# A change to a kernel

A Trainium2 kernel in raw Bass. Each change is traced through the code before it is run; then its result is given, and at the end why.

## The inputs

From the reference program:

~~~python
D_MODEL = 1024
BATCH = 1
SEQ = 512
DEPTH = 1
N_BRANCH = 3
MIX_W = D_MODEL // 2
RWKV_HEAD = 64
RWKV_HEADS = MIX_W // RWKV_HEAD
RWKV_DECAY_RANK = 64
RWKV_A_RANK = 64
RWKV_G_RANK = 128
RWKV_GN_EPS = RWKV_HEAD * 1e-5
S5_GROUP = 16
S5_GROUPS = MIX_W // S5_GROUP
S5_STATE = 64
GLA_HEADS = 4
GLA_DV = MIX_W // GLA_HEADS
GLA_DK = GLA_DV // 2
GLA_GATE_RANK = 16
GLA_GATE_NORM = 16.0
GLA_CHUNK = 64
N_MEM = 256
XA_HEADS = 4
XA_HEAD = D_MODEL // XA_HEADS
D_FF = 2816
CONV_W = 3
NORM_EPS = 1e-6
RWKV_SIZES = (MIX_W, MIX_W, MIX_W, RWKV_DECAY_RANK, RWKV_A_RANK, RWKV_G_RANK)
RWKV_COLS = 3 * MIX_W + RWKV_DECAY_RANK + RWKV_A_RANK + RWKV_G_RANK
S5_COLS = MIX_W
GLA_SIZES = (GLA_HEADS * GLA_DK, GLA_HEADS * GLA_DK, MIX_W, GLA_GATE_RANK, MIX_W)
GLA_COLS = 2 * GLA_HEADS * GLA_DK + 2 * MIX_W + GLA_GATE_RANK
GATE_COLS = N_BRANCH * D_MODEL
IN_SIZES = (RWKV_COLS, S5_COLS, GLA_COLS, GATE_COLS)
N_IN = RWKV_COLS + S5_COLS + GLA_COLS + GATE_COLS
DEPTH_2 = 2
def setup_inputs(seed=0):
    out = dict(first_inputs(seed))
    for name, value in second_inputs(seed + 1).items():
        if name != "x":
            out[name + "_2"] = value
    return out
def setup_inputs(seed=0):
    import zlib
    import numpy as np
    out = dict(_drawn_inputs(seed))
    spreads = {}
    factors = {'rw_w_up': 3.807,
     'rw_a0': 4.933,
     'rw_k_k': 8.0,
     'rw_k_a': 8.0,
     'rw_ln_w': 8.0,
     'rw_ln_b': 8.0,
     's5_a_re': 64.0,
     's5_a_im': 40.856,
     's5_b_re': 58.808,
     's5_b_im': 57.624,
     's5_c_re': 58.96,
     's5_c_im': 57.256,
     's5_log_step': 42.312,
     's5_b_glu': 8.0,
     'gla_norm': 8.0,
     'norm_mem': 8.0,
     'norm_xattn': 8.0,
     'norm_ffn': 3.951,
     'ffn_conv_b': 3.916,
     'ctx_2': 4.053,
     'norm_mix_w_2': 3.673,
     'attn_q_norm_2': 8.0,
     'attn_k_norm_2': 8.0,
     'hgrn_out_norm_2': 6.91,
     'norm_ffn_w_2': 3.218}
    for name, (base, spread) in spreads.items():
        noise = np.random.default_rng([zlib.crc32(name.encode()), seed]).standard_normal(out[name].shape)
        drawn = base * np.exp(spread * noise) if base else spread * noise
        out[name] = __import__('jax').numpy.asarray(drawn.astype(out[name].dtype))
    for name, factor in factors.items():
        out[name] = (out[name] * factor).astype(out[name].dtype)
    return out
~~~

## The kernel

This version passes the check below. Parts that the changes do not touch are left out, as marked.

~~~python
import itertools
import math
from contextlib import ExitStack, contextmanager
import numpy as np
import concourse.bass as bass
from concourse import mybir
from concourse.alu_op_type import AluOpType as ALU
F32 = mybir.dt.float32
F32R = mybir.dt.float32r
ACT = mybir.ActivationFunctionType
AX = mybir.AxisListType
P = 128
# ... lines 13 to 62 left out
        self.sem, self.base = sem, 0
    def at(self, k, i=None, per=0):
        return self.base + k if i is None else i * per + (self.base + k)
# ... lines 66 to 69 left out
        self.eng, self.sem, self.n, self.i, self.per = eng, count.sem, count.base, None, 0
# ... lines 71 to 183 left out
class Split:
# ... lines 185 to 188 left out
    def at(self, t, cols, rows=slice(0, P)):
        c = slice(cols.start - self.first, cols.stop - self.first)
        return self.hi[rows, t, c], self.lo[rows, t, c]
    def operand(self, cols):
        return lambda kk: self.at(kk, cols)
def low_part(e, out, x, hi):
    e.eng.tensor_tensor(out, x, hi.bitcast(F32), ALU.subtract).then_inc(e.sem, e.tick())
# ... lines 196 to 207 left out
        before = sum(1 for x in lay.owner[:n % lay.per_slot + 1] if x == name) + (n // lay.per_slot) * len(mine)
        return lay.k.emptied[name].sem, self.value(lay.k.emptied[name].base, len(mine), before)
class Layer:
    def __init__(self, k, section, nslots, tiles, nparts, on, split=False):
# ... lines 212 to 259 left out
    def __init__(self, name, src, width, bank, part=0, scale=None, wait=None):
        self.name, self.src, self.width, self.bank = name, src, width, bank
        self.part, self.scale, self.wait = part, scale, wait
# ... lines 263 to 265 left out
class Normed:
# ... lines 267 to 269 left out
        self.shift, self.on, self.part, self.eps, self.behind = shift, on, part, eps, behind
        self.root, self.scaled = root, scaled
        self.split = isinstance(dst(0), tuple)
    def place(self, k, stack):
# ... lines 274 to 278 left out
        self.rooted, self.made, self.rounded, self.ready = (k.count(f"{self.name}_{x}") for x in (
            "rooted", "scaled", "rounded", "normed"))
# ... lines 281 to 291 left out
    def by_scalar_rounding(self, e, t):
# ... lines 293 to 300 left out
        e.eng.sem_inc(self.rounded.sem, 1)
    def by_scaler(self, e, first_weights=None):
# ... lines 303 to 320 left out
        for t in range(DT + 1):
# ... lines 322 to 326 left out
            if t:
                hi, lo = self.dst(t - 1)
                x = self.scaled[(t - 1) % 2]
                eng.wait_ge(self.rounded.sem, self.rounded.at(t))
                if self.shift is None:
                    low_part(e, lo, x, hi)
                elif self.on == "vector":
                    eng.scalar_tensor_tensor(lo, x, self.shift(t - 1), hi.bitcast(F32), ALU.add, ALU.subtract).then_inc(e.sem, e.tick())
# ... lines 335 to 349 left out
def linear(k, section, parts, evac, nslots=None, kt=DT, tiles=4, on="vector", per=1, beside=None, more=None,
           weights_move=False, keep_free=0, sums=(), norms=(), fetch=None, low_on="vector",
           aside=None, then=None):
    on = [on] * tiles if isinstance(on, str) else on
# ... lines 354 to 360 left out
    rounded, ready = k.count("weights_rounded"), k.count("weights_split")
# ... lines 362 to 372 left out
    with ExitStack() as stack:
# ... lines 374 to 397 left out
        def high(e, place):
            s, i, j = place
            if pieces > 1 and i is None and s == j == 0:
# ... lines 401 to 405 left out
                e.eng.sem_inc(rounded.sem, 1)
# ... lines 407 to 415 left out
            e.eng.sem_inc(rounded.sem, 1)
# ... lines 417 to 419 left out
        def low(e, place):
            s, i, j = place
            b = (s * tiles + j) % 2
            e.eng.wait_ge(rounded.sem, made(rounded, place))
# ... lines 424 to 426 left out
        with k.stage() as (block, ends):
# ... lines 428 to 451 left out
            def _(pe):
                for s, i in lay.walk(lambda: pe.Fori(0, lay.rounds)):
                    parity = (lay.g0 + s) % 2 if split else lay.wait_slot(pe, s, i)
                    for j, part, at_ in lay.accumulators(s, i):
# ... lines 456 to 458 left out
                        if split and part == 0:
# ... lines 460 to 462 left out
                            elif not in_pieces:
                                pe.wait_ge(rounded.sem, made(rounded, (s, i, j)))
# ... lines 465 to 561 left out
def first_block(k, inputs_loaded):
    s = k.arena1
    X = k.X
    k.H = H = Split(k, "normed", L, s, first=CTX)
# ... lines 566 to 624 left out
        ends.update(squared=DT, squares_added=1, squares_summed=1, prepared=1)
# ... lines 626 to 669 left out
def at(buf, t, a=None, b=None):
    a = 0 if a is None else a
    b = buf.shape[2] if b is None else b
    if isinstance(t, int):
        return buf[:, t, a:b]
    return buf[:, bass.ds(t, 1), a:b].rearrange("p a n -> p (a n)")
# ... lines 676 to 712 left out
def rwkv_inputs(k, PR, A, G, KK, LD, GKD, CW, Y, norm_of):
# ... lines 714 to 719 left out
    with ExitStack() as s:
# ... lines 721 to 787 left out
        def by_vector(e, n):
# ... lines 789 to 794 left out
            if 7 <= n < 7 + MT:
# ... lines 796 to 802 left out
                v.tensor_tensor(LD[:, t, :], PR[:, 12 + t, :], LD[:, t, :], ALU.subtract).then_inc(e.sem, e.tick())
# ... lines 804 to 829 left out
def rwkv_chunks(k, PR, B, KK, LX, Y, CW):
# ... lines 831 to 852 left out
    with ExitStack() as s:
# ... lines 854 to 878 left out
        with k.stage() as (block, ends):
# ... lines 880 to 1024 left out
            def _(v):
# ... lines 1026 to 1044 left out
                for i in range(NCK + 1):
                    j, x, y = i - 1, i % 2, (i - 1) % 2
                    prep, state = i < NCK, j >= 0
                    if prep:
# ... lines 1049 to 1052 left out
                        tt(INV[x][:], mask("id64"), N[:], ALU.subtract).then_inc(e.sem, e.tick())
# ... lines 1054 to 1083 left out
                    if prep:
# ... lines 1085 to 1091 left out
                        tt(INV[x][:], INV[x][:], half(3, 0), ALU.subtract).then_inc(e.sem, e.tick())
# ... lines 1093 to 1099 left out
                        tt(INV[x][:], INV[x][:], half(3, 0), ALU.subtract).then_inc(e.sem, e.tick())
# ... lines 1101 to 1186 left out
        S = k.sb("s5_gate", [P, MT, L], s)
# ... lines 1188 to 1198 left out
def s5_states(k, U, Y, s):
# ... lines 1200 to 1215 left out
    with k.stage() as (block, ends):
# ... lines 1217 to 1235 left out
        def _(v):
# ... lines 1237 to 1247 left out
            v.tensor_scalar(w["t1"], w["tau"], RMID, RMID, ALU.add, ALU.subtract).then_inc(e.sem, e.tick())
            v.wait_ge(e.sem, e.now())
            t(w["tau"], w["tau"], w["t1"], ALU.subtract).then_inc(e.sem, e.tick())
# ... lines 1251 to 1271 left out
            for out, x, y, op in (("fre", re, im, ALU.add), ("fim", im, re, ALU.subtract)):
# ... lines 1273 to 1285 left out
        ends.update(small_weights_loaded=48, squashed=2, operands_ready=1)
# ... lines 1287 to 1290 left out
    with k.stage() as (block, ends):
        @block.gpsimd
        def _(g):
            e = k.engine(g, "gpsimd_steps", ends)
            for i in range(ST):
# ... lines 1296 to 1299 left out
                g.tensor_tensor(a, a, RND[:, i % 2], ALU.subtract).then_inc(e.sem, e.tick())
# ... lines 1301 to 1354 left out
        def _(v):
# ... lines 1356 to 1365 left out
            t(SC[:, 0], part[:, 0], SCN[:, 0], ALU.subtract).then_inc(e.sem, e.tick())
            t(SCN[:, 0], SCN[:, 0], part[:, 0], ALU.subtract).then_inc(e.sem, e.tick())
            v.scalar_tensor_tensor(SCN[:, 1], SCN[:, 1], -1.0, part[:, 1], ALU.mult, ALU.subtract).then_inc(e.sem, e.tick())
            v.wait_ge(e.sem, e.now())
            v.sem_inc(folded.sem, 1)
            for i in range(ST):
# ... lines 1372 to 1382 left out
                t(IN[:, 1, :], IN[:, 1, :], TMP[:, 1, :], ALU.subtract).then_inc(e.sem, e.tick())
# ... lines 1384 to 1400 left out
        ends.update(turns_ready=ST, angles_ready=ST, tables_ready=ST, drive_used=ST, products_ready=ST, operands_ready=ST,
                    exps_ready=ST, exps_used=MT, products_taken=1)
def gla(k, Y, GKD):
# ... lines 1404 to 1408 left out
    with ExitStack() as s:
# ... lines 1410 to 1473 left out
        def by_vector(e, n):
# ... lines 1475 to 1494 left out
            if n == 4:
                v.tensor_tensor(chunks(KL), last.rearrange("p t (c n) -> p t c n", n=1).to_broadcast([P, 2, NCK, C]),
                                chunks(GB[:]), ALU.subtract).then_inc(e.sem, e.tick())
# ... lines 1498 to 1618 left out
        ends.update(gla_updates_made=NCK // 2, gla_states_ready=NCK - 1, gla_outputs_made=4, gla_squares_ready=4,
                    gla_squares_summed=4, gla_roots_ready=4)
def cross_attention(k):
    X = k.X
    context_loaded = k.count("context_loaded")
    with ExitStack() as s0:
        H = Split(k, "normed", L, s0, first=CTX)
        with ExitStack() as s:
# ... lines 1627 to 1649 left out
            for h in range(4):
                jobs.append(Job(q=[Q[:, 2 * h + d, :] for d in range(2)], k=[KT[:, 2 * h + d, :] for d in range(2)],
                                keys=MEM, queries=L,
# ... lines 1653 to 1661 left out
class Job:
    def __init__(self, q, k, keys, queries, v, out):
        self.q, self.k, self.keys, self.queries, self.v, self.out = q, k, keys, queries, v, out
def attention(k, jobs, scale):
    units = [(j, qt) for j, job in enumerate(jobs) for qt in range(job.queries // P)]
    last_of = {}
    for u, (j, qt) in enumerate(units):
        last_of[j] = u
    n_units = len(units)
    kmax = max(j.keys for j in jobs)
    qmax = max(j.queries for j in jobs)
# ... lines 1673 to 1676 left out
    scored, maxed, exped, normed, turned, kept_s, kept_v, made, taken = (k.count(x) for x in (
        "scores_ready", "maximum_ready", "exps_ready", "probs_ready", "probs_turned", "turned_kept_scalar",
        "turned_kept_vector", "products_ready", "products_taken"))
    with ExitStack() as s:
# ... lines 1681 to 1683 left out
        parted = k.count("output_parted")
        MX, NM, SM, RS = (k.sb("at_" + x, [P, 2], s) for x in ("max", "bias", "sum", "inverse"))
        with k.stage() as (block, ends):
            def finished(u):
                return units[u][0] if 0 <= u < n_units and last_of[units[u][0]] == u else None
            @block.tensor
            def _(pe):
                def score(u):
                    j, qt = units[u]
# ... lines 1693 to 1702 left out
                def turn(u):
                    job = jobs[units[u][0]]
                    pe.wait_ge(normed.sem, normed.at(u + 1))
# ... lines 1706 to 1712 left out
                def product(j):
# ... lines 1714 to 1717 left out
                    for o in range(len(job.out)):
# ... lines 1719 to 1723 left out
                        ps = k.PS[6 + n % 2][base:base + r.hi.shape[0], 0:job.queries]
                        for c in range(job.keys // P):
                            mm = pe.matmul(ps, job.v[o](c), PT[:, j % 2, c, 0:job.queries], start=(c == 0),
# ... lines 1727 to 1730 left out
                for u in range(n_units + 2):
                    if u + 2 < n_units:
# ... lines 1733 to 1735 left out
                    if u < n_units:
                        turn(u)
            @block.vector
            def _(v):
                e = k.engine(v, "vector_steps", ends)
                def maximum(u):
                    job = jobs[units[u][0]]
# ... lines 1743 to 1752 left out
                def out(j):
                    job = jobs[j]
                    for o in range(len(job.out)):
# ... lines 1756 to 1759 left out
                        ps = k.PS[6 + n % 2][base:base + r.hi.shape[0], 0:job.queries]
                        if n >= 2:
                            v.wait_ge(parted.sem, parted.at(n - 1))
                        v.tensor_copy(OS[base:base + r.hi.shape[0], n % 2, 0:job.queries], ps).then_inc(e.sem, e.tick())
                        v.wait_ge(e.sem, e.now())
                        v.sem_inc(taken.sem, 1)
                def normalise(u):
                    x = slice(u % 2, u % 2 + 1)
                    probs = PB[:, u % 2, 0:jobs[units[u][0]].keys]
# ... lines 1769 to 1771 left out
                    v.tensor_scalar(probs, probs, RS[:, x], None, ALU.mult).then_inc(normed.sem, 1)
                def keep(u):
                    j, qt = units[u]
# ... lines 1775 to 1781 left out
                for u in range(n_units + 3):
                    if u + 1 < n_units:
                        maximum(u + 1)
                    if u < n_units:
                        normalise(u)
                    if 1 <= u <= n_units:
# ... lines 1788 to 1792 left out
            def _(g):
                e = k.engine(g, "gpsimd_steps", ends)
                for n, (j, o) in enumerate(outs):
                    r = jobs[j].out[o]
                    base = r.partition_start
                    x = OS[base:base + r.hi.shape[0], n % 2, 0:jobs[j].queries]
# ... lines 1799 to 1803 left out
                    g.sem_inc(parted.sem, 1)
                ends["gpsimd_steps"] = e.n - k.pool_steps.base
            @block.scalar
            def _(a):
                e = k.engine(a, "scalar_steps", ends)
                def exponentials(u):
                    job = jobs[units[u][0]]
# ... lines 1811 to 1819 left out
                def keep(u):
                    j, qt = units[u]
# ... lines 1822 to 1829 left out
                for u in range(n_units + 1):
                    if u >= 1:
                        keep(u - 1)
                    if u + 1 < n_units:
                        exponentials(u + 1)
                ends["scalar_steps"] = e.n - k.act_steps.base
            ends.update(output_parted=len(outs), scores_ready=n_units, maximum_ready=n_units, exps_ready=n_units, probs_ready=n_units,
                        probs_turned=n_units, turned_kept_scalar=n_units, turned_kept_vector=n_units,
                        products_ready=len(outs), products_taken=len(outs))
def conv_ffn(k):
    X = k.X
    squashed = k.count("squashed")
    with ExitStack() as s:
        U = Split(k, "ffn_hidden", L, s, first=CTX, tiles=FT)
        with ExitStack() as s1:
            H = Split(k, "normed", L, s1, first=CTX)
# ... lines 1846 to 1884 left out
def second_block(k):
# ... lines 1886 to 1906 left out
    def swiglu_latent(up, down, layer):
        with ExitStack() as s1:
            U = Split(k, "ffn_hidden", L, s1, first=CTX, tiles=FT)
            with ExitStack() as s2:
                H = Split(k, "normed", L, s2, first=CTX)
# ... lines 1912 to 1947 left out
    with ExitStack() as s1:
        H = Split(k, "normed", T, s1)
# ... lines 1950 to 1958 left out
    with ExitStack() as s1:
        OH = k.sb("hgrn_out", [P, DT, L], s1)
        with ExitStack() as s2:
            H = Split(k, "normed", T, s2)
# ... lines 1963 to 1975 left out
        both = [H.operand(LAT), H.operand(CTX_)]
# ... lines 1977 to 1994 left out
QUERIES_AHEAD = 4
def pair_attention(k, Q, KH, KL, V, H, scale):
    pairs = [(t, LAT, T) for t in range(DT)] + [(t, CTX_, CTX) for t in range(DT)]
    groups = [(j, qt) for j, (t, cols, keys) in enumerate(pairs) for qt in range((cols.stop - cols.start) // P)]
    units = [(g, p) for g in range(len(groups)) for p in range(2)]
    last_group = {}
    for g, (j, qt) in enumerate(groups):
        last_group[j] = g
    n_units, n_groups, n_pairs = len(units), len(groups), len(pairs)
    scored, maxed, exped, inverted, normed, turned, kept_s, kept_v, multiplied, high_taken, low_taken = (
        k.count(x) for x in ("scores_ready", "maximum_ready", "exps_ready", "sums_inverted", "probs_ready", "probs_turned",
                             "turned_kept_scalar", "turned_kept_vector", "group_multiplied",
                             "output_high_taken", "products_taken"))
    rounded, parted = k.count("queries_rounded"), k.count("queries_parted")
    with ExitStack() as s:
        QS = k.sb("pa_queries", [P, 2 * QUERIES_AHEAD, P], s, F32R)
        PB = k.sb("pa_probs", [P, 3, T], s)
        PT = k.sb("pa_turned", [P, 2, 2, T // P, P], s)
        MX, NM, SM, RS = (k.sb("pa_" + x, [P, 4], s) for x in ("max", "bias", "sum", "inverse"))
        flat = k.BANKS[:].rearrange("p b n -> p (b n)")
        def of(u):
            g, p = units[u]
            j, qt = groups[g]
            t, cols, keys = pairs[j]
            return g, p, j, qt, t, cols, keys
        def queries(u):
            g, p, j, qt, t, cols, keys = of(u)
            return Q[rows(p), t, cols.start + qt * P:cols.start + qt * P + P]
        def split_at(keys):
            n = keys // P
            return n, (n * 2 + 2) // 3 if n > 2 else 1
        def rows(p):
            return slice(64 * p, 64 * p + 64)
        with k.stage() as (block, ends):
            @block.tensor
            def _(pe):
                def score(u):
                    g, p, j, qt, t, cols, keys = of(u)
                    pe.wait_ge(parted.sem, parted.at(u + 1))
                    if u >= 2:
                        pe.wait_ge(exped.sem, exped.at(u - 1))
                    b, kv = 2 * (u % 2), 2 * (t // 4) + p
                    q = QS[:, u % (2 * QUERIES_AHEAD), :]
                    for c in range(0, keys, 512):
                        w = min(512, keys - c)
                        pe.matmul(k.PS[b + c // 512][:, 0:w], q, KH[:, kv, c:c + w], start=True, stop=False)
                        mm = pe.matmul(k.PS[b + c // 512][:, 0:w], q, KL[:, kv, c:c + w], start=False, stop=True)
                    mm.then_inc(scored.sem, 1)
                def turn(u):
                    keys = of(u)[6]
                    n, a = split_at(keys)
                    pe.wait_ge(normed.sem, normed.at(u + 1))
                    if u:
                        pe.wait_ge(kept_s.sem, kept_s.at(u))
                        pe.wait_ge(kept_v.sem, kept_v.at(u))
                    for c in range(n):
                        x = c if c < a else c - a
                        mm = pe.transpose(k.PS[4 + (c >= a)][:, x * P:x * P + P],
                                          PB[:, u % 3, c * P:c * P + P], k.const("ident"))
                    mm.then_inc(turned.sem, 1)
                def multiply(g):
                    j, qt = groups[g]
                    t, cols, keys = pairs[j]
                    pe.wait_ge(kept_s.sem, kept_s.at(2 * g + 2))
                    pe.wait_ge(kept_v.sem, kept_v.at(2 * g + 2))
                    if qt == 0 and j >= 2:
                        pe.wait_ge(high_taken.sem, high_taken.at(j - 1))
                        pe.wait_ge(low_taken.sem, low_taken.at(j - 1))
                    n = keys // P
                    for c in range(n):
                        for p in range(2):
                            kv = 2 * (t // 4) + p
                            mm = pe.matmul(k.PS[6 + j % 2][rows(p), qt * P:qt * P + P], V[:, c, 64 * kv:64 * kv + 64],
                                           PT[:, g % 2, p, c, :], start=(c == 0), stop=(c == n - 1))
                    mm.then_inc(multiplied.sem, 1)
                score(0)
                score(1)
                for u in range(n_units + 3):
                    if u + 2 < n_units:
                        score(u + 2)
                    if u % 2 == 1 and u >= 3 and (u - 3) // 2 < n_groups:
                        multiply((u - 3) // 2)
                    if u < n_units:
                        turn(u)
# ... lines 2079 to 2089 stand in the diff
                    v.wait_ge(scored.sem, scored.at(u + 1))
                    v.tensor_reduce(MX[:, x], flat[:, b * 512:b * 512 + keys], AX.X, ALU.max).then_inc(e.sem, e.tick())
                    v.wait_ge(e.sem, e.now())
                    v.tensor_scalar(NM[:, x], MX[:, x], -scale, None, ALU.mult).then_inc(maxed.sem, 1)
                def invert(u):
                    x = slice(u % 4, u % 4 + 1)
                    v.wait_ge(exped.sem, exped.at(u + 1))
                    v.reciprocal(RS[:, x], SM[:, x]).then_inc(inverted.sem, 1)
                def keep(u):
                    g, p, j, qt, t, cols, keys = of(u)
                    n, a = split_at(keys)
                    v.wait_ge(turned.sem, turned.at(u + 1))
                    if p == 0 and g >= 2:
                        v.wait_ge(multiplied.sem, multiplied.at(g - 1))
                    v.tensor_copy(PT[:, g % 2, p, a:n, :],
                                  k.PS[5][:, 0:(n - a) * P].rearrange("p (c n) -> p c n", n=P)).then_inc(kept_v.sem, 1)
                def low(j):
                    t, cols, keys = pairs[j]
                    hi, lo = H.at(t, cols)
# ... lines 2109 to 2116 stand in the diff
                        maximum(u + 1)
                    if u < n_units:
# ... lines 2119 to 2126 stand in the diff
                            low(groups[g][0])
                v.wait_ge(low_taken.sem, low_taken.at(n_pairs))
# ... lines 2129 to 2135 stand in the diff
                    g.tensor_scalar(probs, probs, RS[:, x], 1.0, ALU.mult, ALU.mult).then_inc(normed.sem, 1)
            @block.scalar
            def _(a):
                e = k.engine(a, "scalar_steps", ends)
                def part(u):
                    p, x = units[u][1], u % (2 * QUERIES_AHEAD)
                    if u >= 2 * QUERIES_AHEAD:
                        a.wait_ge(scored.sem, scored.at(u - 2 * QUERIES_AHEAD + 1))
                    a.activation(QS[rows(p), x, :], queries(u), ACT.Copy).then_inc(rounded.sem, 1)
                def exponentials(u):
                    keys = of(u)[6]
                    b, x = 2 * (u % 2), slice(u % 4, u % 4 + 1)
                    a.wait_ge(maxed.sem, maxed.at(u + 1))
                    if u >= 3:
                        a.wait_ge(turned.sem, turned.at(u - 2))
                    a.activation(PB[:, u % 3, 0:keys], flat[:, b * 512:b * 512 + keys], ACT.Exp, scale=scale, bias=NM[:, x],
                                 accum_out=SM[:, x]).then_inc(e.sem, e.tick())
                    a.wait_ge(e.sem, e.now())
                    a.sem_inc(exped.sem, 1)
                def keep(u):
                    g, p, j, qt, t, cols, keys = of(u)
                    n, c = split_at(keys)
                    a.wait_ge(turned.sem, turned.at(u + 1))
                    if p == 0 and g >= 2:
                        a.wait_ge(multiplied.sem, multiplied.at(g - 1))
                    a.activation(PT[:, g % 2, p, 0:c, :], k.PS[4][:, 0:c * P].rearrange("p (c n) -> p c n", n=P),
                                 ACT.Copy).then_inc(kept_s.sem, 1)
                def high(j):
                    t, cols, keys = pairs[j]
                    a.wait_ge(multiplied.sem, multiplied.at(last_group[j] + 1))
                    a.activation(H.at(t, cols)[0], k.PS[6 + j % 2][:, 0:cols.stop - cols.start],
                                 ACT.Copy).then_inc(high_taken.sem, 1)
                for u in range(QUERIES_AHEAD):
                    part(u)
                exponentials(0)
                for u in range(n_units + 6):
                    if u + 1 < n_units:
                        exponentials(u + 1)
                    if 1 <= u <= n_units:
                        keep(u - 1)
                    if u + QUERIES_AHEAD < n_units:
                        part(u + QUERIES_AHEAD)
                    if u >= 5 and (u - 5) % 2 == 0 and (u - 5) // 2 < n_groups:
                        g = (u - 5) // 2
                        if g == last_group[groups[g][0]]:
                            high(groups[g][0])
                ends["scalar_steps"] = e.n - k.act_steps.base
            ends.update(scores_ready=n_units, maximum_ready=n_units, exps_ready=n_units, sums_inverted=n_units,
                        probs_ready=n_units, probs_turned=n_units, turned_kept_scalar=n_units, turned_kept_vector=n_units,
                        group_multiplied=n_groups, output_high_taken=n_pairs,
                        products_taken=n_pairs, queries_rounded=n_units, queries_parted=n_units)
def heads_norm_rope(k, tiles, KH, KL):
    squared, summed, rooted, normed, swapped, turned = (k.count(x) for x in (
        "squared", "squares_summed", "rooted", "operands_ready", "products_ready", "products_taken"))
    logged, keyed = k.count("logs_ready"), k.count("keys_rounded")
    n = len(tiles)
    with ExitStack() as s:
        SQ = k.sb("hn_squares", [P, 2, 2, T // 2], s)
        RS = k.sb("hn_roots", [P, 2, 2, T // 2], s)
        RT = k.sb("hn_turned", [P, L], s)
        ROPE = k.sb("hn_cos_sin", [P, 2, L], s)
        fetched = k.count("small_weights_loaded")
        with k.stage() as (block, ends):
            @block.sync
            def _(sp):
                sp.dma_start(ROPE[:], k.dram["rope"]).then_inc(fetched.sem, 16)
            ends["small_weights_loaded"] = 16
            def halves(x):
                return x.rearrange("p (a n) -> p a n", a=2)
            @block.scalar
            def _(a):
                e = k.engine(a, "scalar_steps", ends)
                a.preload_act_table_set("natural_log_exp_and_others")
                def square(x):
                    if x >= 2:
                        a.wait_ge(summed.sem, summed.at(x - 1))
                    a.activation(SQ[:, x % 2], halves(tiles[x][0]), ACT.Square).then_inc(e.sem, e.tick())
                    a.wait_ge(e.sem, e.now())
                    a.sem_inc(squared.sem, 1)
                square(0)
                for x in range(n):
# ... lines 2217 to 2220 left out
                    if x >= 2:
                        a.wait_ge(normed.sem, normed.at(x - 1))
# ... lines 2223 to 2240 left out
            def _(pe):
# ... lines 2242 to 2248 left out
                def swap(x):
                    pe.wait_ge(normed.sem, normed.at(x + 1))
# ... lines 2251 to 2259 left out
            def _(v):
# ... lines 2261 to 2272 left out
                for x, (q, gain) in enumerate(tiles):
# ... lines 2274 to 2276 left out
                    v.sem_inc(normed.sem, 1)
                    if x:
                        rope(x - 1)
                    if x in (5, 6):
                        m = x - 5
                        v.wait_ge(keyed.sem, keyed.at(m + 1))
                        for p in range(2):
                            own, other = slice(64 * p, 64 * p + 64), slice(64 - 64 * p, 128 - 64 * p)
                            for r in (own, other):
                                v.tensor_tensor(KL[r, 2 * m + p, :], tiles[m][0][own, :], KH[own, 2 * m + p, :].bitcast(F32),
                                                ALU.subtract).then_inc(e.sem, e.tick())
# ... lines 2288 to 2291 left out
def hgrn(k, H, OH, norm_of):
# ... lines 2293 to 2326 left out
    with ExitStack() as s:
        def sb(name, shape, dtype=F32):
            return k.sb("hg_" + name, shape, s, dtype)
        XF = k.X[:].rearrange("p t n -> p (t n)")
# ... lines 2331 to 2333 left out
        QS = XF[:, x0 + 3 * L:x0 + 4 * L]
# ... lines 2335 to 2360 left out
        with k.stage() as (block, ends):
# ... lines 2362 to 2372 left out
            def _(g):
                e = k.engine(g, "gpsimd_steps", ends)
                def low(wt):
# ... lines 2376 to 2380 left out
                    g.tensor_tensor(out, tile_weights(wt), hi.bitcast(F32), ALU.subtract).then_inc(n["weights_split"].sem, 1)
# ... lines 2382 to 2497 left out
            def _(a):
# ... lines 2499 to 2512 left out
                def keep(h, first, last):
                    if h >= heads:
                        return
                    for x in range(first, last):
# ... lines 2517 to 2530 left out
                        else:
                            if h:
                                a.wait_ge(n["queries_scaled"].sem, n["queries_scaled"].at(2 * h))
                            a.activation(QS, ps, ACT.Copy).then_inc(n["projections_kept"].sem, 1)
# ... lines 2535 to 2597 left out
            def _(v):
                e = k.engine(v, "vector_steps", ends)
                t = v.tensor_tensor
                def lower_bounds():
# ... lines 2602 to 2604 left out
                    t(LT[:, 1, :], l0, LT[:, 0, :], ALU.subtract).then_inc(e.sem, e.tick())
                    v.wait_ge(e.sem, e.now())
                    t(LT[:, 2, :], l1, LT[:, 0, :], ALU.subtract).then_inc(e.sem, e.tick())
# ... lines 2608 to 2632 left out
                def lefts(h):
# ... lines 2634 to 2640 left out
                    for d in range(2):
# ... lines 2642 to 2645 left out
                        if d == 0:
                            v.tensor_copy(q4[:, :, 0, :], l4[:, :, 0, :]).then_inc(e.sem, e.tick())
                            t(q4[:, :, 1:, :], l4[:, :, 1:, :], l4[:, :, 0:NS - 1, SUB - 1:SUB].to_broadcast(
                                [P, LHALF, NS - 1, SUB]), ALU.subtract).then_inc(e.sem, e.tick())
                        else:
                            v.tensor_copy(q4[:, :, NS - 1, :], l4[:, :, NS - 1, :]).then_inc(e.sem, e.tick())
                            t(q4[:, :, 0:NS - 1, :], l4[:, :, 0:NS - 1, :], l4[:, :, 1:, 0:1].to_broadcast(
                                [P, LHALF, NS - 1, SUB]), ALU.subtract).then_inc(e.sem, e.tick())
                        for b in (range(1, NS) if d == 0 else range(NS - 1)):
                            w = slice(0, SUB * (b + 1)) if d == 0 else slice(SUB * b, C)
                            x = SUB * b - 1 if d == 0 else SUB * (b + 1)
                            t(KI[:, d, :, b, w], lat[:, :, x:x + 1].to_broadcast([P, LHALF, w.stop - w.start]),
                              lat[:, :, w], ALU.subtract).then_inc(e.sem, e.tick())
                        x = C - 1 if d == 0 else 0
                        t(halves(KE[:, d, :]), every[:, :, x:x + 1].to_broadcast([P, NHALF, C]), every,
                          ALU.subtract).then_inc(e.sem, e.tick())
# ... lines 2662 to 2682 left out
                def scale_queries(h, d):
# ... lines 2684 to 2686 left out
                    t(QD[:, d, :], QS, QD[:, d, :], ALU.mult).then_inc(e.sem, e.tick())
                    t(QF[:, d, :], QS, QF[:, d, :], ALU.mult).then_inc(e.sem, e.tick())
# ... lines 2689 to 2723 left out
                            v.tensor_scalar(SS[:, d, 0, :], bank(h, ("update", d, 0))[:, 0:P], EC[:, d, c:c + 1], None,
                                            ALU.mult).then_inc(e.sem, e.tick())
# ... lines 2726 to 2908 left out
~~~

## The check

Each version is built for the chip and then run in the instruction-level simulator with its race detector on. The run must end, and the outputs must be finite and agree with the reference within bounds. A version can fail by a data race, a semaphore race, a deadlock, NaN or inf, wrong values, a read of memory that it has not written, or a refusal by the build. The simulator fills memory that was never written with NaN and refuses most reads of bytes that still belong to an earlier tile. The race detector takes semaphore waits and drains, with what follows from them, as order. Queue order serves between TensorE's matmuls and transposes, except in the row-tile case below; on another engine it does not order a compute instruction's write after an earlier compute instruction's read, whatever the distance. It also counts as data races, when nothing orders them, two engines on one PSUM bank and 32-partition quadrant, reads included; two matmuls from different row tiles of one tiling mode into one bank and quadrant; and two Pool instructions in which different Q7 cores both read or both write the same 16 partitions, the cores being counted from each operand's start partition. A wait on an engine's compute instruction covers its earlier compute instructions. Most reads of SBUF or PSUM bytes last written under another tensor's name are refused, padding included.

## Change 1, to the kernel above

~~~diff
--- before.py
+++ after.py
@@ -2079,11 +2079,6 @@
             @block.vector
             def _(v):
                 e = k.engine(v, "vector_steps", ends)
-                def part(u):
-                    p, x = units[u][1], u % (2 * QUERIES_AHEAD)
-                    v.wait_ge(rounded.sem, rounded.at(u + 1))
-                    v.tensor_tensor(QS[rows(1 - p), x, :], queries(u), QS[rows(p), x, :].bitcast(F32),
-                                    ALU.subtract).then_inc(parted.sem, 1)
                 def maximum(u):
                     keys = of(u)[6]
                     b, x = 2 * (u % 2), slice(u % 4, u % 4 + 1)
@@ -2109,8 +2104,6 @@
                     v.wait_ge(high_taken.sem, high_taken.at(j + 1))
                     v.tensor_tensor(lo, k.PS[6 + j % 2][:, 0:cols.stop - cols.start], hi.bitcast(F32),
                                     ALU.subtract).then_inc(low_taken.sem, 1)
-                for u in range(QUERIES_AHEAD):
-                    part(u)
                 maximum(0)
                 for u in range(n_units + 6):
                     if u + 1 < n_units:
@@ -2119,8 +2112,6 @@
                         invert(u)
                     if 1 <= u <= n_units:
                         keep(u - 1)
-                    if u + QUERIES_AHEAD < n_units:
-                        part(u + QUERIES_AHEAD)
                     if u >= 5 and (u - 5) % 2 == 0 and (u - 5) // 2 < n_groups:
                         g = (u - 5) // 2
                         if g == last_group[groups[g][0]]:
@@ -2129,7 +2120,18 @@
                 ends["vector_steps"] = e.n - k.dve_steps.base
             @block.gpsimd
             def _(g):
+                def part(u):
+                    p, x = units[u][1], u % (2 * QUERIES_AHEAD)
+                    g.wait_ge(rounded.sem, rounded.at(u + 1))
+                    g.tensor_tensor(QS[rows(1 - p), x, :], queries(u), QS[rows(p), x, :].bitcast(F32),
+                                    ALU.subtract).then_inc(parted.sem, 1)
+                    g.wait_ge(parted.sem, parted.at(u + 1))
+                for u in range(QUERIES_AHEAD):
+                    part(u)
                 for u in range(n_units):
+                    if u and u + QUERIES_AHEAD - 1 < n_units:
+                        g.wait_ge(normed.sem, normed.at(u))
+                        part(u + QUERIES_AHEAD - 1)
                     x = slice(u % 4, u % 4 + 1)
                     probs = PB[:, u % 3, 0:of(u)[6]]
                     g.wait_ge(inverted.sem, inverted.at(u + 1))
~~~

### Trace

1. The hunks in order.
- Hunk 1 removes the vector `part(u)`, with its wait on `rounded`, its write of `QS[rows(1 - p), x, :]` and its increment of `parted`.
- Hunks 2 and 3 remove its vector calls.
- Hunk 4 adds the same `part` on GpSimd, followed by `g.wait_ge(parted.sem, parted.at(u + 1))`. It is called for u = 0..3, then as `part(u + 3)` in trip u ≥ 1 behind `g.wait_ge(normed.sem, normed.at(u))`.

2. Counts. GpSimd issues part(0..3), then part(4) in trip 1, part(5) in trip 2, and part(n_units − 1) in trip n_units − 4. Each unit is issued once, so `parted` ends at n_units, matching `queries_parted=n_units`. It still has a single incrementer, so `parted.at(u + 1)` on TensorE means part(u) is done.

3. Do the removed vector waits leave a gap? Only the wait on `rounded` leaves the vector queue. No remaining printed vector instruction touches `QS` or `Q`. `maximum` waits on `scored`, `invert` on `exped`, and `keep` on `turned` and `multiplied`, so each keeps its own guard.

4. Can it deadlock?
- The scalar prelude runs part(0..3) with no waits, so `rounded` reaches 4. GpSimd parts 0..3 run and `score(0)` and `score(1)` follow.
- TensorE trip u issues `score(u + 2)`, needing part(u+2), issued in GpSimd trip u−1, before scale(u−1).
- GpSimd trip u−1 needs `normed.at(u - 1)`, its own earlier scale, and scalar part(u+2), issued in scalar trip u−2 after `exponentials(u - 1)` and `keep(u - 3)`.
- For u = 5: score(7) needs GpSimd trip 4, scalar trip 3, exponentials(4) and keep(2). These need score(4), turn(1) and turn(2), all issued by TensorE trip 2.
- scale(u) sits behind part(u+3), which needs scalar trip u−1: exponentials(u) and keep(u−2), hence turn(u−2). turn(u) needs scale(u). Every edge points backwards, and no cycle forms.

5. Reuse of a `QS` slot. Slot x = u % 8. part(8) rewrites slot 0, which score(0) read. Scalar part(8) waits `scored.at(1)` before incrementing `rounded` to 9, and GpSimd waits `rounded.at(9)`. That chain orders the GpSimd write of the other half after the matmul read. Slot parity equals p, so GpSimd always writes the same half of a slot. Scalar part(8) overwrites `QS[rows(0), 0]`, which GpSimd part(0) read. The chain `parted.at(1)`, score(0), `scored.at(1)` closes that.

6. Read after write. The high half is written by ScalarE before `rounded.at(u + 1)`. Both halves are complete before `parted.at(u + 1)`, under the name `pa_queries`. `Q` is read where the vector version read it, and nothing printed in this stage writes it.

7. Pool neighbours. part(u) reads 64 partitions from 64p and writes 64 from 64(1−p). Counted from each operand's start partition, cores 0–3 serve them. The scaling `g.tensor_scalar(probs, probs, ...)` starts at partition 0 on 128 partitions, so partitions 64–79 go to core 4. For p = 1, part reads partitions 64–79 with core 0, and for p = 0 it writes them with core 0. Different cores thus share the same 16 partitions, which the check counts as a race unless ordered. The Trainium skill, "GPSIMD Engine Reference", states that consecutive Pool instructions are no barrier between cores.
- part(0) then part(1): `parted.at(1)` is waited between them. The same holds through part(3).
- part(3) then scale(0): `parted.at(4)` is waited.
- scale(0) then part(4): `normed.at(1)` is waited, which scale(0) increments on completion.
- Middle trip 5: `normed.at(5)` covers scale(4), then part(8), `parted.at(9)`, then scale(5).
- Last part, in trip n_units − 4: the same pair of waits applies.
- Later trips have scale after scale, both starting at partition 0, so each core keeps its partitions.
Every part is fenced on both sides.

8. Is the operand legal on GpSimd? All three operands are in SBUF as far as printed, and the allocation of `Q` is left out. The output is `F32R` and one input is bitcast to `F32`. The GpSimd line `g.tensor_tensor(out, tile_weights(wt), hi.bitcast(F32), ALU.subtract)` has that form, but its dtypes are left out. The two inputs share `rows(p)`, so NCC_IBIR297, which compares input start partitions, does not apply. The output starts 64 partitions away from the inputs. The check's core rule counts from each operand's own start partition, which describes operands with differing starts. On whether the build accepts a shifted Pool output, the Trainium skill does not say, so this stays open.

9. Values. The subtraction is the same fp32 operation on the same operands. No space is added.

10. Weighing. No ordering fault is found. The riskiest new access is part reading partitions 64–127 with cores 0–3 beside the scaling. It is closed by `g.wait_ge(normed.sem, normed.at(u))` before it and `g.wait_ge(parted.sem, parted.at(u + 1))` after it. The remaining risk is a build refusal of the partition-shifted `F32R` output on GpSimd. The version is expected to pass.

Verdict before the run: it passes the check (chance of passing: 72 in 100).

### Result

The version passed the check. It also gave the right result on a Trainium2 chip.

## Why change 1 passed

A near version failed with a data race:

~~~text
RaceCondition: Serialization hazard (Pool instruction with Q7 core 0 reading SBUF partitions 64-79 then Pool instruction with Q7 core 4 reading SBUF partitions 64-79): the earlier instruction is Pool instruction #164 and engine Pool is only synchronized with Pool instructions through #162 when the current instruction issues; two Q7 cores both reading, or both writing, the same 16 SBUF partitions at the same time can corrupt data and hang the Pool engine (seen on trn2 hardware). Make the Pool engine wait for the earlier instruction's completion before it issues the current one.
Earlier instruction:
[cut]
~~~

From that version to this one:

~~~diff
--- before.py
+++ after.py
@@ -2126,8 +2126,10 @@
                     g.tensor_tensor(QS[rows(1 - p), x, :], queries(u), QS[rows(p), x, :].bitcast(F32),
                                     ALU.subtract).then_inc(parted.sem, 1)
+                    g.wait_ge(parted.sem, parted.at(u + 1))
                 for u in range(QUERIES_AHEAD):
                     part(u)
                 for u in range(n_units):
                     if u and u + QUERIES_AHEAD - 1 < n_units:
+                        g.wait_ge(normed.sem, normed.at(u))
                         part(u + QUERIES_AHEAD - 1)
                     x = slice(u % 4, u % 4 + 1)
~~~

The risk lies in `part` on GpSimd: its operands `QS[rows(p), x, :]` and `queries(u)` start at partition 64 when p = 1, while the scaling `g.tensor_scalar(probs, probs, ...)` starts at partition 0. By the check's rule, cores are counted from each operand's start partition, so core 0 reads partitions 64-79 in `part` and core 4 reads them in the scaling. That rule comes from the check and the message. The Trainium skill, "GPSIMD Engine Reference", states that consecutive Pool instructions are no barrier between cores.

In the near version neither wait exists. GpSimd issues part(0) to part(3), then scale(0). The message names #164 as earlier, with order only through #162. The pair is likely part(3), p = 1, then scale(0): on the vector queue `invert(0)` stands behind `maximum(1)`, which waits `scored.at(2)`, and score(1) waited `parted.at(2)`, so scale(0) is ordered only after part(1), two parts before part(3), as #162 stands to #164. On trn2 this has been seen to corrupt data and hang the engine, as the message says; the near version was not run on a chip. `g.wait_ge(parted.sem, parted.at(u + 1))` orders each part before the next Pool instruction and closes this pair. `g.wait_ge(normed.sem, normed.at(u))` orders scale(u − 1) before part(u + 3); a version lacking only that line is not run. The kernel before change 1 has only scalings, all from partition 0, in this GpSimd block.

The trace in hindsight. Step 7 decided it: it named core 0 against core 4 on partitions 64-79, as the message does, and closed "part(3) then scale(0)" with `parted.at(4)` and the reverse order with `normed.at(u)`. Step 8 rested on left-out lines, the allocation of `Q` and the dtypes of the GpSimd `low` line. Its open doubt, whether a partition-shifted `F32R` output is accepted on GpSimd, is settled: the build took it, and the chip run gave the right result.

To carry over. When an instruction whose operand starts at partition 64 moves onto GpSimd beside instructions that start at partition 0, work out which Q7 core serves each 16 partitions in both neighbours, and where different cores both read or both write the same 16 partitions, check that a wait that covers the earlier instruction's completion, or an explicit drain, stands before and after it.
